# A change to a kernel

A Trainium2 kernel in raw Bass. Each change is traced through the code before it is run; then its result is given, and at the end why.

## The inputs

From the reference program:

~~~python
D_MODEL = 2048
BATCH = 1
SEQ = 256
DEPTH = 1
CONV_WIDTH = D_MODEL // 2
CONV_K = 3
HEAD_DIM = 128
ATTN_WIDTH = D_MODEL // 2
N_HEADS = ATTN_WIDTH // HEAD_DIM
D_FF = 4 * D_MODEL
BLOCK_Q = 128
EPS = 1e-6
SPLIT_SIZES = (CONV_WIDTH, CONV_WIDTH, CONV_WIDTH,
               ATTN_WIDTH, ATTN_WIDTH, ATTN_WIDTH,
               N_HEADS, D_MODEL, D_MODEL)
IN_COLS = sum(SPLIT_SIZES)
SPLIT_POINTS = tuple(int(v) for v in np.cumsum(SPLIT_SIZES)[:-1])
MIX_WIDTH = D_MODEL
ATTN_WIDTH_2 = MIX_WIDTH // 2
ATTN_HEADS = ATTN_WIDTH_2 // HEAD_DIM
POOL_WIDTH = MIX_WIDTH - ATTN_WIDTH_2
POOL_WINDOWS = (2, 4, 8, 16)
POOL_GROUPS = len(POOL_WINDOWS)
POOL_GROUP_WIDTH = POOL_WIDTH // POOL_GROUPS
IN_WIDTH = 3 * ATTN_WIDTH_2 + POOL_WIDTH
MOBA_BLOCK = 256
MOBA_TOPK = 3
Q_CHUNK = 64
REL_BUCKETS = 32
REL_MAX_DIST = 1024
D_FF_2 = 256 * ((8 * D_MODEL // 3 + 255) // 256)
CONV_WIDTH_2 = 3
NEG = -1e30
_drawn_inputs = setup_inputs
def setup_inputs(seed=0):
    out = dict(first_inputs(seed))
    for name, value in second_inputs(seed + 1).items():
        if name != "x":
            out[name + "_2"] = value
    return out
def setup_inputs(seed=0):
    import zlib
    import numpy as np
    out = dict(_drawn_inputs(seed))
    spreads = {}
    factors = {'b_gate': 8.0,
     'g_mlp': 3.001,
     'attn_norm_g_2': 4.535,
     'q_norm_g_2': 8.0,
     'k_norm_g_2': 8.0,
     'ffn_norm_g_2': 4.358,
     'conv_b_2': 8.0}
    for name, (base, spread) in spreads.items():
        noise = np.random.default_rng([zlib.crc32(name.encode()), seed]).standard_normal(out[name].shape)
        drawn = base * np.exp(spread * noise) if base else spread * noise
        out[name] = __import__('jax').numpy.asarray(drawn.astype(out[name].dtype))
    for name, factor in factors.items():
        out[name] = (out[name] * factor).astype(out[name].dtype)
    return out
~~~

## The kernel

This version passes the check below. Parts that the changes do not touch are left out, as marked.

~~~python
import concourse.bass as bass
from concourse import mybir
from contextlib import ExitStack
P = 128
T = 256
D = 2048
NKC = D // P
CW = 1024
FF2 = 5632
FT = FF2 // P
EPS = 1e-6
SCALE = 128.0 ** -0.5
NR = 5
NS = 5
AHEAD = NS - 1
UNIT = 1024
C_ID, C_J, C_TRI, C_ONE, C_M, C_IC = 0, 128, 256, 384, 512, 768
C_N = 832
class Queue:
    def __init__(self, sem):
        self.sem, self.n, self.prog, self.seen = sem, 0, [], {}
    def wait(self, deps):
        for d in deps:
            if d is None:
                continue
            if isinstance(d, list):
                self.wait(d)
                continue
            sem, value = d
            if self.seen.get(id(sem), 0) < value:
                self.seen[id(sem)] = value
                self.prog.append(("wait", sem, value))
    def do(self, method, *args, after=(), inc=True, chain=False, **kw):
        self.wait(after)
        if chain:
            self.wait([self.now])
        self.prog.append(("op", method, args, kw, (self.sem, 1) if inc else None))
        if inc:
            self.n += 1
        return self.now
    def dma(self, method, out, in_, sem, after=(), **kw):
        self.wait(after)
        self.prog.append(("op", method, (out, in_), kw, (sem, 16)))
    def step(self, method, *args, after=(), **kw):
        return self.do(method, *args, after=after, chain=True, **kw)
    @property
    def now(self):
        return (self.sem, self.n)
    def play(self, eng):
        for step in self.prog:
            if step[0] == "wait":
                eng.wait_ge(step[1], step[2])
            else:
                ins = step[1](*step[2], **step[3])
                if step[4]:
                    ins.then_inc(*step[4])
def build(nc, io):
    f32, f32r = mybir.dt.float32, mybir.dt.float32r
    ALU, AF, AX = mybir.AluOpType, mybir.ActivationFunctionType, mybir.AxisListType.X
    add, sub, mul, mx = ALU.add, ALU.subtract, ALU.mult, ALU.max
    ctx = ExitStack()
    with ctx:
        def sb(name, shape, dt=f32, c=ctx):
            return c.enter_context(nc.sbuf_tensor(name, shape, dt))
        def sem(name):
            return ctx.enter_context(nc.semaphore(name))
        RAW = sb("RAW", [P, NR, UNIT])
        WH = sb("WH", [P, NS, UNIT], f32r)
        WL = sb("WL", [P, NS, UNIT], f32r)
        XT = sb("XT", [P, 2, D])
        XHL = sb("XHL", [P, NKC, 2 * T], f32r)
        TA = sb("TA", [P, 4, T])
        TB = sb("TB", [P, 4, 272])
        TC = sb("TC", [P, 4, 272])
        PB = sb("PB", [P, 4, 384])
        PT = sb("PT", [P, 4, 384])
        VEC = sb("VEC", [P, 512])
        CONST = sb("CONST", [P, C_N])
        RB = sb("RB", [P, T])
        SM = sb("SM", [P, 128])
        NC = sb("NC", [P, 64])
        DG = sb("DG", [P, 2, P])
        SQ = sb("SQ", [P, 512])
        with ExitStack() as c:
            Q1 = sb("Q1", [P, 8, T], c=c)
            K1 = sb("K1", [P, 8, T], c=c)
            V1 = sb("V1", [P, 2, 1024], c=c)
            SEL = sb("SEL", [40, 8, P], f32r, c=c)
            CR = sb("CR", [40, T], f32r, c=c)
            LF2 = sb("LF2", [P, 2, 40], c=c)
            FTR = sb("FTR", [16, T], c=c)
        with ExitStack() as c:
            sb("QKpad", [P, 4096], c=c)
            OH = sb("OH", [32, 512], c=c)
            RELT = sb("RELT", [32, 8], c=c)
            ER = sb("ER", [8, 384], c=c)
            VR = sb("VR", [P, 4, P], c=c)
        with ExitStack() as c:
            sb("SQpad", [P, 2048], c=c)
            SQA = sb("SQA", [P, 4, T], c=c)
            SQB = sb("SQB", [P, 4, T], c=c)
        MHL = sb("MHL", [P, NKC, 2 * T], f32r)
        with ExitStack() as c:
            sb("QK2pad", [P, 4096], c=c)
            GF = sb("GF", [P, D], c=c)
        with ExitStack() as c:
            Q2 = sb("Q2", [P, 8, T], c=c)
            K2 = sb("K2", [P, 8, T], c=c)
            V2 = sb("V2", [P, 2, 1024], c=c)
            BIAS = sb("BIAS", [P, 8, T], c=c)
        AHL = sb("AHL", [P, 8, 2 * T], f32r)
        CHL = sb("CHL", [P, 8, 2 * T], f32r)
        PS = ctx.enter_context(nc.psum_tensor("PS", [P, 8, 512], f32))
        ERD = nc.dram_tensor("er_scratch", [8, 384], f32).ap()
        ID = CONST[:, C_ID:C_ID + P]
        ONE = CONST[:, C_ONE:C_ONE + P]
        M = CONST[:, C_M:C_M + T]
        s_raw = [sem(f"s_raw{i}") for i in range(NR)]
        s_x = [sem(f"s_x{i}") for i in range(5)]
        s_id, s_gm = sem("s_id"), sem("s_gm")
        s_vr = sem("s_vr")
        s_const = sem("s_const")
        s_rel = sem("s_rel")
        s_er = sem("s_er")
        s_wp = sem("s_wp")
        s_gf = sem("s_gf")
        s_out = [sem("s_out0"), sem("s_out1")]
        PE = Queue(sem("s_pe"))
        V = Queue(sem("s_dve"))
        A = Queue(sem("s_act"))
        SP = Queue(None)
        mm, tt, ts = nc.tensor.matmul, nc.vector.tensor_tensor, nc.vector.tensor_scalar
        stt = nc.vector.scalar_tensor_tensor
        act = nc.scalar.activation
        def over4(ap, n=4):
            return ap[:, None, :].to_broadcast([P, n, ap.shape[-1]])
        units = []
        w1 = io["w_in"][0]
        w2 = io["w_in_2"][0]
        made = {}
        def stream(w, row0, kcs, col0, ncols, per):
            key = (w.tensor.name, w.offset, row0, tuple(kcs), col0, ncols)
            if key not in made:
                made[key] = []
                for i in range(0, len(kcs), per):
                    r = row0 + kcs[i] * P
                    src = w[r:r + per * P, col0:col0 + ncols].rearrange("(k p) n -> p k n", p=P)
                    units.append((src, per, ncols))
                    made[key].append((len(units) - 1, kcs[i:i + per]))
            return made[key]
        def weight_order():
            k16, k8 = list(range(NKC)), list(range(8))
            def put(w, ks, col, row0=0):
                stream(w, row0, ks, col, 512, 2)
# ... lines 155 to 166 left out
            for g in range(4):
                put(io["w_mix_out"][0], k16, 512 * g)
            for seg in range(4):
                for g in range(4):
                    put(io["w_ff1"][0], k16, 2048 * seg + 512 * g)
                for g in range(4):
                    put(io["w_ff2"][0], k16, 512 * g, 2048 * seg)
            for c in (0, 1024, 512, 1536, 3072, 3584):
                put(w2, k16, c)
# ... lines 176 to 182 left out
            for what, si, g in FFN2:
                if what == "gate":
                    put(io["w_up_2"][0], k16, 512 * g)
                elif what == "val":
                    put(io["w_up_2"][0], k16, FF2 + 512 * g)
                else:
                    g0, g1 = SEGS[si]
                    put(io["w_down_2"][0], list(range(4 * (g1 - g0))), 512 * g, 512 * g0)
# ... lines 191 to 193 left out
        SEGS = ((0, 3), (3, 7), (7, 11))
# ... lines 195 to 203 left out
        WO_ORDER = [8, 9, 10, 11, 0, 1, 2, 3, 12, 13, 14, 15, 4, 5, 6, 7]
        POOL_AT = (8, 14)
# ... lines 206 to 208 left out
        def wview(buf, u):
            _, per, n = units[u]
            return buf[:, u % (NR if buf is RAW else NS), 0:per * n].rearrange("p (k n) -> p k n", k=per)
        def paired(u):
            return WH[:, u % NS, 0:NKC * 16].rearrange("p (k n) -> p k n", k=NKC)
        def load_to(u):
            while state["load"] <= min(u, len(units) - 1):
                i = state["load"]
                SP.dma(nc.sync.dma_start, wview(RAW, i), units[i][0], s_raw[i % NR], after=[raw_free.get(i - NR)])
                state["load"] += 1
        def split_to(u):
# ... lines 220 to 231 left out
        free = [[], []]
# ... lines 233 to 235 left out
        tk = {}
        def later(gen):
            pending.append(gen)
        def pump():
            if pending:
                try:
                    next(pending[0])
                except StopIteration:
                    pending.pop(0)
                    evac_done[0] = V.now
        def flush():
            while pending:
                pump()
        def need(key, d=None):
            d = tk if d is None else d
            while key not in d:
                assert pending, key
                pump()
            return d[key]
        def side():
            s = turn[0]
            while free[s] is None:
                assert pending
                pump()
            PE.wait([free[s]])
            free[s] = None
            return s, 4 * s
        def take():
            s, b = side()
            turn[0] ^= 1
            return s, b
        def feature_item(parts, src, tok, mid=(), small=False):
            s, b = side() if small else take()
            mid = dict(mid)
            for n, (u, kcs, banks, first, last) in enumerate(parts):
                split_to(u)
                PE.wait([split_done[u]])
                h, l = wview(WH, u), wview(WL, u)
                for k, kc in enumerate(kcs):
                    PE.wait([need(kc, tok)])
                    for j, bank in enumerate(banks):
                        st = first and k == 0
                        en = last and k == len(kcs) - 1
                        PE.do(mm, PS[:, b + bank, :], h[:, k, j * P:(j + 1) * P], src[:, kc, :],
                              start=st, stop=False, inc=False)
                        end = j == len(banks) - 1 and k == len(kcs) - 1
                        t = PE.do(mm, PS[:, b + bank, 0:T], l[:, k, j * P:(j + 1) * P], src[:, kc, 0:T],
                                  start=False, stop=en, inc=end)
                hl_free[u] = t
                split_to(u + AHEAD)
                pump()
                pump()
                if n in mid:
                    for fn in mid[n]:
                        fn()
            if not small:
                flush()
            return s, b, t
        def f_item():
            (u, kcs), = stream(w1, 0, ALLK, C0["f"], 8, 16)
            s, b = take()
            split_to(u)
            PE.wait([split_done[u]])
            for kc in kcs:
                t = PE.do(mm, PS[0:16, b, :], paired(u)[:, kc, :], XHL[:, kc, :], start=kc == 0, stop=kc == NKC - 1,
                          inc=kc == NKC - 1)
            hl_free[u] = t
            split_to(u + AHEAD)
            def rest():
                tk["ft"] = V.step(nc.vector.tensor_reduce, FTR[:], PS[0:16, b, :].rearrange("p (h t) -> p t h", h=2),
                                  AX, add, after=[t])
                free[s] = [tk["ft"]]
                yield
            later(rest())
        def wide(w, row0, kcs, col0):
            st = stream(w, row0, kcs, col0, 512, 2)
            return [(u, k, range(4), i == 0, i == len(st) - 1) for i, (u, k) in enumerate(st)]
        def token_item(units_, src, tok, n, mid=(), at=None):
            s, b = at or take()
            mid = dict(mid)
            total = sum(len(k) for _, k in units_)
            seen = 0
            for i, (u, kcs) in enumerate(units_):
                split_to(u)
                PE.wait([split_done[u]])
                h, l = wview(WH, u), wview(WL, u)
                for k, kc in enumerate(kcs):
                    PE.wait([need(kc, tok)])
                    seen += 1
                    for tb in range(2):
                        xh = src[:, kc, tb * P:(tb + 1) * P]
                        xl = src[:, kc, T + tb * P:T + (tb + 1) * P]
                        o = PS[:, b + tb, 0:n]
                        PE.do(mm, o, xh, h[:, k, :], start=seen == 1, stop=False, inc=False)
                        PE.do(mm, o, xh, l[:, k, :], start=False, stop=False, inc=False)
                        t = PE.do(mm, o, xl, h[:, k, :], start=False, stop=seen == total,
                                  inc=tb == 1 and k == len(kcs) - 1)
                hl_free[u] = t
                split_to(u + AHEAD)
                pump()
                pump()
                if i in mid:
                    for fn in mid[i]:
                        fn()
            flush()
            return s, b, t
        def fold(s, b, t):
            a = A.step(nc.scalar.copy, TA[:], PS[:, b:b + 4, T:2 * T], after=[t, evac_done[0]])
            v = V.step(tt, TA[:], TA[:], PS[:, b:b + 4, 0:T], add, after=[a])
            free[s] = [v]
            return v
        def fold_scaled(it, r, rt):
            v = fold(*it)
            yield
            v = V.step(tt, TA[:], TA[:], over4(r), mul, after=[v, rt])
            yield
            return v
        def split4(dst, c0, after, tok):
            a = A.step(act, dst[:, c0:c0 + 4, 0:T], TA[:], AF.Copy, after=after)
            v = V.step(tt, dst[:, c0:c0 + 4, T:2 * T], TA[:], dst[:, c0:c0 + 4, 0:T].bitcast(f32), sub, after=[a])
            for c in range(4):
                tok[c0 + c] = v
        def split_gain(dst, c, src, col, after):
            a = A.do(act, dst[:, c, 0:T], src, AF.Copy, scale=VEC[:, col:col + 1], after=after)
            return V.do(stt, dst[:, c, T:2 * T], src, VEC[:, col:col + 1], dst[:, c, 0:T].bitcast(f32), mul, sub,
                        after=[a])
        def rsqrt(dst, ms, tmp, t):
            a = A.step(act, dst, ms, AF.Ln, after=[t])
            a = A.step(act, dst, dst, AF.Exp, scale=-0.5, after=[a])
            v = V.step(tt, tmp, dst, dst, mul, after=[a])
            yield
            v = V.step(tt, tmp, tmp, ms, mul, after=[v])
            v = V.step(ts, tmp, tmp, -0.5, 1.5, mul, add, after=[v])
            yield
            return V.step(tt, dst, dst, tmp, mul, after=[v])
        SUM1, SUM2 = NC[:, 0:8], NC[:, 8:16]
        MS, MS2, TMP = NC[:, 16:18], NC[:, 18:20], NC[:, 20:22]
        R = {n: NC[:, 24 + 2 * i:26 + 2 * i] for i, n in enumerate(("r1", "r2", "rf", "r3", "r4"))}
        def squares(sums, g, n, t):
            for tb in range(2):
                a = A.step(act, SQ[:, 0:n], XT[:, tb, n * g:n * g + n], AF.Square,
                           accum_out=sums[:, 4 * tb + g:4 * tb + g + 1], after=[t])
            return a
        def mean_square(dst, sums, t, eps, k=4):
            v = V.step(nc.vector.tensor_reduce, dst, sums.rearrange("p (b g) -> p b g", b=2)[:, :, 0:k], AX, add,
                       after=[t])
            return V.step(ts, dst, dst, 1.0 / D, eps, mul, add, after=[v])
        def diagonal(key, t):
            for tb in range(2):
                v = V.step(ts, DG[:, tb, :], ID, R[key][:, tb:tb + 1], None, mul, after=[t, spread_read[0]])
            return v
        def norm_columns(key, skey, k=4):
            t = need(skey)
            def rest():
                v = mean_square(MS, SUM1, t, EPS, k)
                v = yield from rsqrt(R[key], MS, TMP, v)
                tk[key, "column"] = v
                tk[key, "diagonal"] = diagonal(key, v)
                yield
            later(rest())
        spread_read = [None]
        def spread_item(key):
            t = need((key, "diagonal"))
            s, b = side()
            PE.wait([t])
            for tb in range(2):
                e = PE.do(mm, PS[:, b, tb * P:(tb + 1) * P], ONE, DG[:, tb, :], start=True, stop=True, inc=tb == 1)
            spread_read[0] = e
            def rest():
                tk[key] = V.step(nc.vector.tensor_copy, RB[:], PS[:, b, 0:T], after=[e])
                free[s] = [tk[key]]
                yield
            later(rest())
        def split_bank(dst, c, ps, col, after, tok):
            a = [A.do(act, dst[:, c + i, 0:T], ps[:, T * i:T * i + T], AF.Copy, scale=VEC[:, col + i:col + i + 1],
                      after=after) for i in range(2)][-1]
            for i in range(2):
                tok[c + i] = V.do(stt, dst[:, c + i, T:2 * T], ps[:, T * i:T * i + T], VEC[:, col + i:col + i + 1],
                                  dst[:, c + i, 0:T].bitcast(f32), mul, sub, after=[a])
            return tok[c + 1]
        def turn_x_item(g, gain, tok):
            t = need(("x", g))
            s, b = side()
            PE.wait([t])
            for i in range(4):
                for tb in range(2):
                    o = (i % 2) * T + tb * P
                    e = PE.do(nc.tensor.transpose, PS[:, b + i // 2, o:o + P],
                              XT[:, tb, 512 * g + P * i:512 * g + P * i + P], ID, inc=i == 3 and tb == 1)
            def rest():
                for n in range(2):
                    c = 4 * g + 2 * n
                    v = split_bank(XHL, c, PS[:, b + n, :], gain + c, [e], tok)
                    yield
                free[s] = [v]
                tk["turned", g] = v
            later(rest())
        def v_evac(it, key, dst, col0, rc, extra=None):
            s, b, t = it
            for tb in range(2):
                a = A.do(act, dst[:, tb, col0:col0 + 512], PS[:, b + tb, :], AF.Copy, scale=R[rc][:, tb:tb + 1],
                         after=[t, tk[rc, "column"], extra])
            free[s] = [a]
            tk[key] = a
            yield
        def proj_evac(it, key, dst, c0, rkey, scale=1.0, extra=None):
            v = fold(*it)
            yield
            tk[key] = V.step(stt, dst[:, c0:c0 + 4, :], TA[:], scale, over4(RB[:]), mul, mul,
                             after=[v, tk[rkey], extra])
            yield
# ... lines 447 to 465 left out
        def turn_item(key, pkey):
            pt = need(pkey)
            s, b = side()
            PE.wait([pt])
            for h in range(4):
                for dst, src in ((0, 256), (128, 0), (256, 128)):
                    e = PE.do(nc.tensor.transpose, PS[:, b + h, dst:dst + P], PB[:, h, src:src + P], ID,
                              inc=h == 3 and dst == 256)
            pb_free[0] = e
            def rest():
                a = A.step(nc.scalar.copy, PT[:], PS[:, b:b + 4, 0:384], after=[e, pt_free[0]])
                free[s] = [a]
                tk[key] = a
                yield
            later(rest())
        def pv_item(h0, vv, dst, keys, tok):
            after = [need(k) for k in keys]
            s, b = side()
            PE.wait([after])
            for h in range(4):
                c = (h0 + h) * P
                PE.do(mm, PS[:, b + h, 0:T], vv[:, 0, c:c + P], PT[:, h, 0:T], start=True, stop=False, inc=False)
                e = PE.do(mm, PS[:, b + h, P:T], vv[:, 1, c:c + P], PT[:, h, T:384], start=False, stop=True,
                          inc=h == 3)
            pt_free[0] = e
            def rest():
                a = A.step(act, dst[:, h0:h0 + 4, 0:T], PS[:, b:b + 4, 0:T], AF.Copy, after=[e])
                v = V.step(tt, dst[:, h0:h0 + 4, T:2 * T], PS[:, b:b + 4, 0:T],
                           dst[:, h0:h0 + 4, 0:T].bitcast(f32), sub, after=[a])
                free[s] = [v]
                for h in range(4):
                    tok[h0 + h] = v
                yield
            later(rest())
        def residual_evac(it, g, key=None, scaled=None):
            s, b, t = it
            x4 = XT[:, :, 512 * g:512 * g + 512]
            if scaled:
                for tb in range(2):
                    v = V.step(stt, XT[:, tb, 512 * g:512 * g + 512], XT[:, tb, 512 * g:512 * g + 512],
                               R[scaled][:, tb:tb + 1], PS[:, b + tb, :], mul, add,
                               after=[t, tk[scaled, "column"]])
            else:
                v = V.step(tt, x4, x4, PS[:, b:b + 2, :], add, after=[t])
            free[s] = [v]
            tk["x", g] = v
            yield
# ... lines 513 to 516 left out
        xd = io["x"][0].rearrange("(t p) n -> p t n", p=P)
        A.dma(nc.scalar.dma_start, CONST[:, 0:P], io["const"][:, 0:P], s_id)
        A.dma(nc.scalar.dma_start, VR[0:16, 0, :], io["g_mix"].rearrange("a (r c) -> (a r) c", c=P), s_gm)
        x_piece = [0, 1, 2, 2, 3, 3, 4, 4]
        for i, (c0, c1) in enumerate(((0, 256), (256, 512), (512, 1024), (1024, 1536), (1536, 2048))):
            SP.dma(nc.sync.dma_start, XT[:, :, c0:c1], xd[:, :, c0:c1], s_x[i])
        load_to(NR - 1)
        SP.dma(nc.sync.dma_start, CONST[:, P:C_N], io["const"][:, P:C_N], s_const)
        def table(name):
            A.prog.append(("op", nc.scalar.preload_act_table_set, (name,), {}, None))
        LN_EXP, LN, SIG = "natural_log_exp_and_others", "natural_log", "sigmoid_and_others"
        G_MIX, G_MLP, G_FIN, G_AT2, G_FF2, B_GATE, P_SC, Q_G, K_G = 0, 16, 32, 48, 64, 80, 112, 120, 121
        CONV1, CB2 = 128, 152
        def cw2(j, t):
            n = j * 88 + t
            return 256 + n if n < 256 else 240 + n - 256
        def rows(ap):
            return ap.rearrange("a (r c) -> (a r) c", c=P)
        c2 = rows(io["conv_w_2"][0])
        loads = [(16, rows(io["g_mlp"])), (32, io["g_final"].rearrange("(r c) -> r c", c=P)),
# ... lines 537 to 540 left out
        for at, src in loads:
            r = at % P
            SP.dma(nc.sync.dma_start, VR[r:r + src.shape[0], at // P, :], src, s_vr)
        vr_t = (s_vr, 16 * len(loads))
        table(LN_EXP)
        SP.dma(nc.sync.dma_start, SM[:, 64:72], io["b_f"].to_broadcast([P, 8]), s_rel)
        SP.dma(nc.sync.dma_start, RELT[:], io["rel_bias_2"].rearrange("h b -> b h"), s_rel,
              allow_slow_non_contiguous=True)
        SP.dma(nc.sync.dma_start, OH[:], io["onehot"], s_rel)
        rel_t = (s_rel, 48)
        def vec_item():
            s, b = side()
            PE.wait([(s_const, 16), vr_t])
            for g, n in enumerate((122, 120, 128, 128)):
                t = PE.do(nc.tensor.transpose, PS[:, b, g * P:g * P + n], VR[0:n, g, :], ID[0:n, 0:n], inc=g == 3)
            V.step(nc.vector.tensor_copy, VEC[:, 16:122], PS[:, b, 16:122], after=[t])
            V.step(nc.vector.tensor_copy, VEC[:, 128:248], PS[:, b, 128:248])
            v = V.step(nc.vector.tensor_copy, VEC[:, 256:512], PS[:, b, 256:512])
            free[s] = [v]
        ALLK = list(range(NKC))
        K8 = list(range(8))
        xtok = {}
        pend = []
        PE.wait([(s_id, 16)])
        for u in range(8):
            if u == 1:
                PE.wait([(s_gm, 16)])
                t = PE.do(nc.tensor.transpose, PS[:, 7, 0:16], VR[0:16, 0, :], ID[0:16, 0:16])
                gm_t = V.do(nc.vector.tensor_copy, VEC[:, 0:16], PS[:, 7, 0:16], after=[t])
            PE.wait([(s_x[x_piece[u]], 16), gm_t if u == 7 else None])
            for c in range(2):
                for tb in range(2):
                    e = PE.do(nc.tensor.transpose, PS[:, u, c * T + tb * P:c * T + (tb + 1) * P],
                              XT[:, tb, (2 * u + c) * P:(2 * u + c + 1) * P], ID, inc=c == 1 and tb == 1)
            pend.append(e)
        first = wide(w1, 0, ALLK, C0["q"])
        for u in range(8):
            v = split_bank(XHL, 2 * u, PS[:, u, :], G_MIX + 2 * u, [pend[u], gm_t], xtok)
            free[u // 4] = [v]
            if u < NS:
                split_to(u)
        def first_squares():
            for g in range(4):
                tk["sum", 0] = squares(SUM1, g, 512, (s_x[4], 16))
                yield
            tk["sum"] = tk["sum", 0]
        later(first_squares())
        def w1_item(name, half=0, mid=()):
            return feature_item(wide(w1, 0, ALLK, C0[name] + 512 * half), XHL, xtok, mid)
        def rel_item():
            s, b = side()
            PE.wait([rel_t])
            e = PE.do(mm, PS[0:8, b, 0:384], RELT[:], OH[:, 0:384], start=True, stop=True)
            v = V.step(nc.vector.tensor_copy, ER[:], PS[0:8, b, 0:384], after=[e])
            free[s] = [v]
            A.dma(nc.scalar.dma_start, ERD, ER[:], s_er, after=[v])
        er_t = (s_er, 16)
        it = feature_item(first, XHL, xtok, {4: [lambda: norm_columns("r1", "sum")], 7: [lambda: spread_item("r1")]})
        later(proj_evac(it, "q0", Q1, 0, "r1", SCALE))
        it = w1_item("k", 0, {2: [vec_item], 3: [rel_item]})
        later(proj_evac(it, "k0", K1, 0, "r1"))
        V.step(tt, SEL[:], ID[0:40, 0:8, None].to_broadcast([40, 8, P]), ID[0:40, 32:40, None].to_broadcast([40, 8, P]),
               add, after=[(s_id, 16)])
        V.step(tt, SM[0:16, 88:96], ID[0:16, 0:8], ID[0:16, 8:16], add)
        lf_zero = V.step(nc.vector.memset, LF2[:], 0.0)
        f_item()
        Z, AB, MN = SM[:, 40:56], SM[:, 72:88], SM[:, 24:40]
        def log_f_item():
            t = need("ft")
            s, b = side()
            PE.wait([t, lf_zero])
            for tb in range(2):
                e = PE.do(mm, PS[:, b, 8 * tb:8 * tb + 8], FTR[:, tb * P:(tb + 1) * P], SM[0:16, 88:96],
                          start=True, stop=True, inc=tb == 1)
            def rest():
                for tb in range(2):
                    v = V.step(stt, Z[:, 8 * tb:8 * tb + 8], PS[:, b, 8 * tb:8 * tb + 8], R["r1"][:, tb:tb + 1],
                               SM[:, 64:72], mul, add, after=[e, tk["r1", "column"], rel_t])
                free[s] = [v]
                v = V.step(ts, AB, Z, -1.0, None, mul, after=[v])
                v = V.step(tt, AB, AB, Z, mx, after=[v])
                a = A.step(act, AB, AB, AF.Exp, scale=-1.0, after=[v])
                table(LN)
                a = A.step(act, AB, AB, AF.Ln, bias=ONE[:, 0:1], after=[a, (s_const, 16)])
                table(LN_EXP)
                v = V.step(ts, MN, Z, 0.0, None, ALU.min, after=[v])
                yield
                for c in (0, 32):
                    tk["lf"] = V.step(tt, LF2[:, :, c:c + 8], MN.rearrange("p (a h) -> p a h", a=2),
                                      AB.rearrange("p (a h) -> p a h", a=2), sub, after=[v, a])
                yield
            later(rest())
        TRI = CONST[:, C_TRI:C_TRI + P]
        TRI1 = CONST[:, C_TRI:C_TRI + 2 * P]
        def running_item():
            t = need("lf")
            s, b = side()
            PE.wait([t])
            PE.do(mm, PS[:, b, 0:8], TRI, LF2[:, 0, 0:8], start=True, stop=True, inc=False)
            PE.do(mm, PS[:, b, 8:16], ONE, LF2[:, 0, 0:8], start=True, stop=False, inc=False)
            PE.do(mm, PS[:, b, 8:16], TRI, LF2[:, 1, 0:8], start=False, stop=True, inc=False)
            PE.do(mm, PS[0:40, b + 1, 0:T], LF2[:, 0, :], TRI1, start=True, stop=False, inc=False)
            e = PE.do(mm, PS[0:40, b + 1, P:T], LF2[:, 1, :], TRI, start=False, stop=True)
            def rest():
                tk["cq"] = V.step(nc.vector.tensor_copy, SM[:, 40:56], PS[:, b, 0:16], after=[e])
                a = A.step(act, CR[:], PS[0:40, b + 1, 0:T], AF.Copy, scale=-1.0, after=[e])
                tk["cr"] = V.step(stt, CR[32:40, :], PS[32:40, b + 1, 0:T], -1.0, CR[32:40, :].bitcast(f32), mul, sub,
                                  after=[a])
                free[s] = [tk["cr"]]
                yield
            later(rest())
        it = token_item(stream(w1, 0, ALLK, C0["v"], 512, 2), XHL, xtok, 512, {3: [log_f_item], 6: [running_item]})
        later(v_evac(it, "v0", V1, 0, "r1", er_t))
        def taps(src, dst, t, cols, bias):
            for i in range(4):
                w = [VEC[:, c:c + 1] for c in cols[i]]
                if bias is None:
                    a = A.do(act, dst[:, i, :], src[:, i, 2:258], AF.Copy, scale=w[2], after=[t])
                else:
                    a = A.do(act, dst[:, i, :], src[:, i, 2:258], AF.Identity, scale=w[2],
                             bias=VEC[:, bias[i]:bias[i] + 1], after=[t])
            yield
            out = []
            for i in range(4):
                out.append(V.do(stt, dst[:, i, :], src[:, i, 1:257], VEC[:, cols[i][1]:cols[i][1] + 1], dst[:, i, :],
                                mul, add, after=[a]))
            yield
            for i in range(4):
                v = V.do(stt, dst[:, i, :], src[:, i, 0:256], VEC[:, cols[i][0]:cols[i][0] + 1], dst[:, i, :],
                         mul, add, after=[out[i]])
            yield
            return v
        def cc_evac(it):
            v = fold(*it)
            yield
            V.step(tt, TB[:, :, 0:T], TA[:], over4(RB[:]), mul, after=[v])
            yield
        def cv_evac(it, g):
            v = yield from fold_scaled(it, RB[:], tk["r1"])
            v = V.step(tt, TC[:, :, 2:258], TA[:], TB[:, :, 0:T], mul, after=[v])
            yield
            tk["y", g] = yield from taps(TC, TB[:, :, 0:T], v,
                                         [[CONV1 + 8 * j + 4 * g + i for j in range(3)] for i in range(4)], None)
        def cb_evac(it, g):
            v = yield from fold_scaled(it, RB[:], tk["r1"])
            v = V.step(tt, TA[:], TA[:], TB[:, :, 0:T], mul, after=[v, tk["y", g]])
            yield
            split4(CHL, 4 * g, [v], ctok)
        def qk1_item(h0, keys, pkey):
            after = [need(k) for k in keys]
            s, b = side()
            PE.wait([after])
            for h in range(4):
                H = h0 + h
                bk = b + h
                PE.do(mm, PS[:, bk, 0:T], Q1[:, H, P:T], K1[:, H, :], start=True, stop=False, inc=False)
                PE.do(mm, PS[:, bk, 0:T], SEL[:, H, :], CR[:], start=False, stop=True, inc=False)
                PE.do(mm, PS[:, bk, T:384], Q1[:, H, 0:P], K1[:, H, 0:P], start=True, stop=False, inc=False)
                e = PE.do(mm, PS[:, bk, T:384], SEL[:, H, :], CR[:, 0:P], start=False, stop=True, inc=h == 3)
            def rest():
                for h in range(4):
                    H = h0 + h
                    V.do(stt, PB[:, h, 0:T], PS[:, b + h, 0:T], SM[:, 48 + H:49 + H], M, add, add,
                         after=[e, tk["cq"], pb_free[0], V.now])
                    v = V.do(stt, PB[:, h, T:384], PS[:, b + h, T:384], SM[:, 40 + H:41 + H], M[:, P:T], add, add)
                free[s] = [v]
                yield
                yield from softmax(pkey, v)
            later(rest())
        V.step(nc.vector.memset, TC[:, :, 0:2], 0.0)
        atok, ctok, mtok = {}, {}, {}
        def attention1(half, n):
            h0 = 4 * half
            q, k, p, pt, v = (f"{x}{half}" for x in ("q", "k", "p", "pt", "v"))
            return ({n: [lambda: qk1_item(h0, [q, k, "cr", "cq"], p)]}, {6: [lambda: turn_item(pt, p)]},
                    {4: [lambda: pv_item(h0, V1, AHL, [pt, v], atok)]})
        m = attention1(0, 6)
        it = w1_item("cc", 0, m[0])
        later(cc_evac(it))
        it = w1_item("cv", 0, m[1])
        later(cv_evac(it, 0))
        it = w1_item("cb", 0, m[2])
        later(cb_evac(it, 0))
        it = w1_item("q", 1)
        later(proj_evac(it, "q1", Q1, 4, "r1", SCALE))
        it = w1_item("k", 1)
        later(proj_evac(it, "k1", K1, 4, "r1"))
        it = token_item(stream(w1, 0, ALLK, C0["v"] + 512, 512, 2), XHL, xtok, 512)
        later(v_evac(it, "v1", V1, 512, "r1"))
# ... lines 730 to 736 left out
        def gate_evac(it, g, half, dst):
            v = yield from fold_scaled(it, RB[:], tk["r1"])
            for i in range(4):
                c = B_GATE + 16 * half + 4 * g + i
                tk["gate", half] = A.do(act, dst[:, i, 0:T], TA[:, i, :], AF.Sigmoid, bias=VEC[:, c:c + 1], after=[v])
            yield
        def conv_evac(it):
            v = fold(*it)
            yield
            V.step(tt, TB[:, :, 0:T], TB[:, :, 0:T], TA[:], mul, after=[v, tk["gate", 0]])
            yield
        def attn_evac(it, g):
            v = fold(*it)
            yield
            v = V.step(tt, TA[:], TA[:], TC[:, :, 0:T], mul, after=[v, tk["gate", 1]])
            yield
            v = V.step(tt, TA[:], TA[:], TB[:, :, 0:T], add, after=[v])
            yield
            split4(MHL, 4 * g, [v], mtok)
# ... lines 756 to 764 left out
            it = feature_item(wide(io["w_attn_out"][0], 0, K8, 512 * g), AHL, atok)
            later(attn_evac(it, g))
        table(LN_EXP)
        branches_t = it[2]
        xtok = {}
        for g in range(4):
            mid = {3: [lambda: turn_x_item(g - 1, G_MLP, xtok)]} if g else {}
            it = token_item(stream(io["w_mix_out"][0], 0, ALLK, 512 * g, 512, 2), MHL, mtok, 512, mid)
            later(residual_evac(it, g, "sum"))
        def ff_evac(it, g, r, tok):
            v = yield from fold_scaled(it, RB[:], tk[r])
            v = V.step(stt, TA[:], TA[:], 0.0, TA[:], mx, mul, after=[v])
            yield
            split4(MHL, 4 * g, [v], tok)
        def final_evac(it, g):
            s, b, t = it
            x4 = XT[:, :, 512 * g:512 * g + 512]
            v = V.step(tt, x4, x4, PS[:, b:b + 2, :], add, after=[t])
            free[s] = [v]
            yield
            a = squares(SUM1, g, 512, v)
            yield
            v = V.step(tt, x4, x4, GF[:, None, 512 * g:512 * g + 512].to_broadcast([P, 2, 512]), mul,
                       after=[a, (s_gf, 16)])
            tk["x", g] = v
            yield
            tk["sum"] = squares(SUM2, g, 512, v)
            if g == 3:
                tk["both sums"] = tk["sum"]
            yield
        def bias_item():
            s, b = side()
            PE.wait([(s_wp, 16)])
            for h in range(8):
                e = PE.do(mm, PS[:, b + h // 2, (h % 2) * T:(h % 2 + 1) * T], CONST[:, C_J:C_J + P], K2[:, h, :],
                          start=True, stop=True, inc=h == 7)
            def rest():
                tk["bias"] = V.step(tt, BIAS[:], PS[:, b:b + 4, :].rearrange("p a (h t) -> p (a h) t", h=2),
                                    over4(M, 8), add, after=[e])
                free[s] = [tk["bias"]]
                yield
            later(rest())
        nxt = {}
        for seg in range(4):
            utok = {}
            for g in range(4):
                if seg == 1 and g == 0:
                    SP.dma(nc.sync.dma_start, K2[:], bass.AP(ERD.tensor, ERD.offset, [[1, P], [384, 8], [1, T]]), s_wp,
                           after=[er_t, branches_t])
                    SP.dma(nc.sync.dma_start, GF[:], io["g_final"].rearrange("(a n) -> a n", a=1).to_broadcast([P, D]),
                           s_gf)
                mid = {2: [lambda: turn_x_item(3, G_MLP, xtok)], 4: [lambda: norm_columns("r2", "sum")],
                       6: [lambda: spread_item("r2")]} if seg == 0 and g == 0 else {}
                it = feature_item(wide(io["w_ff1"][0], 0, ALLK, 2048 * seg + 512 * g), XHL, xtok, mid)
                later(ff_evac(it, g, "r2", utok))
            for g in range(4):
                mid = {5: [bias_item]} if seg == 1 and g == 0 else {}
                if seg == 3 and g:
                    mid = {5: [lambda: turn_x_item(g - 1, G_AT2, nxt)]}
                it = token_item(stream(io["w_ff2"][0], 2048 * seg, ALLK, 512 * g, 512, 2), MHL, utok, 512, mid)
                later(final_evac(it, g) if seg == 3 else residual_evac(it, g))
        xtok = nxt
        def w2_item(col, mid=()):
            return feature_item(wide(w2, 0, ALLK, col), XHL, xtok, mid)
        TQ = TB[:].rearrange("p a b -> p (a b)")[:, 0:1024].rearrange("p (a b) -> p a b", a=4)
        eps_t = V.step(nc.vector.memset, SM[:, 2:3], EPS)
        def norm2_columns():
            t = need("both sums")
            def rest():
                v = mean_square(MS, SUM1, t, EPS)
                v2 = mean_square(MS2, SUM2, t, 0.0)
                tk["rf", "column"] = v = yield from rsqrt(R["rf"], MS, TMP, v)
                v = V.step(tt, MS2, MS2, R["rf"], mul, after=[v, v2])
                v = V.step(tt, MS2, MS2, R["rf"], mul, after=[v])
                v = V.step(ts, MS2, MS2, EPS, None, add, after=[v])
                yield
                v = yield from rsqrt(R["r3"], MS2, TMP, v)
                v = V.step(tt, R["r3"], R["r3"], R["rf"], mul, after=[v])
                tk["r3", "column"] = v
                tk["r3", "diagonal"] = diagonal("r3", v)
                yield
            later(rest())
        def qk_evac(it, key, dst, c0, sq, extra=None):
            yield from proj_evac(it, key, dst, c0, "r3", extra=extra)
            tk[key, "sq"] = A.step(act, sq[:], dst[:, c0:c0 + 4, :], AF.Square, after=[tk[key], extra])
            yield
        def head_norm(key, sq, dst, c0, gcol):
            t = need((key, "sq"))
            s, b = side()
            PE.wait([t])
            for h in range(4):
                e = PE.do(mm, PS[:, b + h // 2, (h % 2) * T:(h % 2 + 1) * T], ONE, sq[:, h, :], start=True, stop=True,
                          inc=h == 3)
            tk[key, "free"] = e
            def rest():
                ps = PS[:, b:b + 2, :]
                r, tmp = (x[:].rearrange("p (a h) t -> p a (h t)", a=2) for x in (TA, TQ))
                a = A.step(act, r, ps, AF.Ln, scale=1.0 / P, bias=SM[:, 2:3], after=[e, evac_done[0], eps_t])
                a = A.step(act, r, r, AF.Exp, scale=-0.5, after=[a])
                a = A.step(act, tmp, r, AF.Square, after=[a])
                yield
                v = V.step(stt, tmp, ps, P * EPS, tmp, add, mul, after=[a])
                free[s] = [v]
                v = V.step(ts, tmp, tmp, -0.5 / P, 1.5, mul, add, after=[v])
                yield
                v = V.step(tt, TA[:], TA[:], TQ[:], mul, after=[v])
                yield
                tk[key, "n"] = V.step(stt, dst[:, c0:c0 + 4, :], dst[:, c0:c0 + 4, :], VEC[:, gcol:gcol + 1], TA[:],
                                      mul, mul, after=[v])
                yield
            later(rest())
        def qk2_item(h0, keys, pkey):
            after = [need(k) for k in keys]
            s, b = side()
            PE.wait([after])
            for h in range(4):
                H = h0 + h
                PE.do(mm, PS[:, b + h, 0:T], Q2[:, H, P:T], K2[:, H, :], start=True, stop=True, inc=False)
                e = PE.do(mm, PS[:, b + h, T:384], Q2[:, H, 0:P], K2[:, H, 0:P], start=True, stop=True, inc=h == 3)
            def rest():
                V.step(stt, PB[:, :, 0:T], PS[:, b:b + 4, 0:T], SCALE, BIAS[:, h0:h0 + 4, :], mul, add,
                       after=[e, tk["bias"], pb_free[0]])
                v = V.do(stt, PB[:, :, T:384], PS[:, b:b + 4, T:384], SCALE, BIAS[:, h0:h0 + 4, P:T], mul, add)
                free[s] = [v]
                yield
                yield from softmax(pkey, v)
            later(rest())
        def pool_evac(it, i):
            v = fold(*it)
            yield
            v = V.step(tt, TC[:, :, 16:272], TA[:], over4(RB[:]), mul, after=[v, tk["r3"]])
            A.step(nc.scalar.copy, TA[:], TC[:, :, 16:272], after=[v])
            copied = A.now
            V.do(nc.vector.memset, TB[:, :, 0:16], 0.0)
            V.do(nc.vector.memset, TC[:, :, 0:16], 0.0)
            v = V.step(tt, TB[:, :, 16:272], TC[:, :, 16:272], TC[:, :, 15:271], add, after=[v])
            yield
            if i == 0:
                v = V.step(tt, TC[:, 2:4, 16:272], TB[:, 2:4, 16:272], TB[:, 2:4, 14:270], add, after=[v, copied])
                sums = ((0, TB, 2), (2, TC, 4))
            else:
                v = V.step(tt, TC[:, :, 16:272], TB[:, :, 16:272], TB[:, :, 14:270], add, after=[v, copied])
                yield
                v = V.step(tt, TB[:, :, 16:272], TC[:, :, 16:272], TC[:, :, 12:268], add, after=[v])
                yield
                v = V.step(tt, TC[:, 2:4, 16:272], TB[:, 2:4, 16:272], TB[:, 2:4, 8:264], add, after=[v])
                sums = ((0, TB, 8), (2, TC, 16))
            yield
            for j, buf, w in sums:
                k = {2: 0, 4: 1, 8: 2, 16: 3}[w]
                ic = CONST[:, C_IC + 16 * k:C_IC + 16 * k + 16]
                o = TA[:, j:j + 2, :]
                x1 = V.step(tt, buf[:, j:j + 2, 16:32], buf[:, j:j + 2, 16:32], over4(ic, 2), mul, after=[v])
                V.step(stt, o[:, :, 16:T], buf[:, j:j + 2, 32:272], 1.0 / w, o[:, :, 16:T], mul, sub,
                       after=[v, copied])
                x2 = V.step(tt, o[:, :, 0:16], buf[:, j:j + 2, 16:32], o[:, :, 0:16], sub, after=[x1])
                yield
            split4(MHL, 8 + 4 * i, [x2], ptok)
        def pool_parts(i):
            parts = []
            for g in (2 * i, 2 * i + 1):
                (u, _), = stream(io["pool_w_2"][0][g], 0, [0, 1], 0, 256, 2)
                n = g % 2
                parts.append((u, [8 + 2 * g, 9 + 2 * g], [2 * n, 2 * n + 1], True, True))
            return parts
        def pooled(it, i):
            v = fold(*it)
            yield
            for j in range(4):
                t = split_gain(MHL, 8 + 4 * i + j, TA[:, j, :], P_SC + 4 * i + j, [v])
                mtok[8 + 4 * i + j] = t
            yield
        def qk_norm(key, sq, dst, c0, gcol):
            return lambda: head_norm(key, sq, dst, c0, gcol)
# ... lines 939 to 951 left out
        def pool_item(i):
            later(pooled(feature_item(pool_parts(i), MHL, ptok, small=True), i))
        def v2_item(i, mid):
            col = 2048 + 512 * i
            at = POOL_AT[i]
            return token_item(stream(w2, 0, ALLK[:at], col, 512, 2) + stream(w2, 0, ALLK[at:], col, 512, 2), XHL,
                              xtok, 512, {**mid, at // 2 - 1: [lambda: pool_item(i)]})
# ... lines 959 to 971 left out
        def up_taps(it, tile0, dst):
            v = fold(*it)
            yield
            v = V.step(tt, TC[:, :, 2:258], TA[:], over4(RB[:]), mul, after=[v, tk["r4"]])
            yield
            return (yield from taps(TC, dst, v, [[cw2(j, tile0 + i) for j in range(3)] for i in range(4)],
                                    [CB2 + tile0 + i for i in range(4)]))
        def gate2_evac(it, g):
            if g == 0:
                V.step(nc.vector.memset, TC[:, :, 0:2], 0.0)
            v = yield from up_taps(it, 4 * g, TB[:, :, 0:T])
            a = A.step(act, TA[:], TB[:, :, 0:T], AF.Sigmoid, after=[v])
            tk["silu"] = V.step(tt, TB[:, :, 0:T], TB[:, :, 0:T], TA[:], mul, after=[a])
            yield
        def val2_evac(it, g, c0, tok):
            v = yield from up_taps(it, FT + 4 * g, TA[:])
            v = V.step(tt, TA[:], TA[:], TB[:, :, 0:T], mul, after=[v, tk["silu"]])
            yield
            split4(MHL, c0, [v], tok)
        def out_evac(it, g):
            s, b, t = it
            for tb, (q, eng) in enumerate(((A, nc.scalar), (SP, nc.sync))):
                o = XT[:, tb, 512 * g:512 * g + 512]
                v = V.step(tt, o, o, PS[:, b + tb, :], add, after=[t])
                q.dma(eng.dma_start, io["out"][0][tb * P:(tb + 1) * P, 512 * g:512 * g + 512], o, s_out[tb], after=[v])
            free[s] = [v]
            yield
# ... lines 999 to 1016 left out
        assert len(units) == n_units == state["split"]
        SP.wait([(s_out[0], 64), (s_out[1], 64), er_t])
        block = ctx.enter_context(nc.Block())
        @block.sync
        def _(eng):
            SP.play(eng)
        @block.scalar
        def _(eng):
            A.play(eng)
        @block.vector
        def _(eng):
            V.play(eng)
        @block.tensor
        def _(eng):
            PE.play(eng)
_INS = ["x", "g_mix", "w_in", "b_f", "b_gate", "conv_w", "w_conv_out", "w_attn_out", "w_mix_out", "g_mlp", "w_ff1",
# ... lines 1033 to 1054 left out
def kernel(**inputs):
# ... lines 1056 to 1063 left out
    for n, a in src.items():
        arrays[f"in_{n}"] = a
        io[n] = nc.dram_tensor(f"in_{n}", a.shape, _mybir.dt.from_np(a.dtype), kind="ExternalInput").ap()
    io["out"] = nc.dram_tensor("out_y", (1, T, D), _mybir.dt.float32, kind="ExternalOutput").ap()
# ... lines 1068 to 1071 left out
~~~

## The check

Each version is built for the chip and then run in the instruction-level simulator with its race detector on. The run must end, and the outputs must be finite and agree with the reference within bounds. A version can fail by a data race, a semaphore race, a deadlock, NaN or inf, wrong values, a read of memory that it has not written, or a refusal by the build. The simulator fills memory that was never written with NaN and refuses most reads of bytes that still belong to an earlier tile.

## Change 1, to the kernel above

~~~diff
--- before.py
+++ after.py
@@ -86,7 +86,7 @@
             K1 = sb("K1", [P, 8, T], c=c)
             V1 = sb("V1", [P, 2, 1024], c=c)
             SEL = sb("SEL", [40, 8, P], f32r, c=c)
-            CR = sb("CR", [40, T], f32r, c=c)
+            CR = sb("CR", [40, 384], f32r, c=c)
             LF2 = sb("LF2", [P, 2, 40], c=c)
             FTR = sb("FTR", [16, T], c=c)
         with ExitStack() as c:
@@ -111,7 +111,7 @@
         AHL = sb("AHL", [P, 8, 2 * T], f32r)
         CHL = sb("CHL", [P, 8, 2 * T], f32r)
         PS = ctx.enter_context(nc.psum_tensor("PS", [P, 8, 512], f32))
-        ERD = nc.dram_tensor("er_scratch", [8, 384], f32).ap()
+        ERD = nc.dram_tensor("er_scratch", [P, 8, 384], f32).ap()
         ID = CONST[:, C_ID:C_ID + P]
         ONE = CONST[:, C_ONE:C_ONE + P]
         M = CONST[:, C_M:C_M + T]
@@ -593,7 +593,7 @@
             e = PE.do(mm, PS[0:8, b, 0:384], RELT[:], OH[:, 0:384], start=True, stop=True)
             v = V.step(nc.vector.tensor_copy, ER[:], PS[0:8, b, 0:384], after=[e])
             free[s] = [v]
-            A.dma(nc.scalar.dma_start, ERD, ER[:], s_er, after=[v])
+            A.dma(nc.scalar.dma_start, ERD.rearrange("p h n -> h p n"), ER[:, None, :].to_broadcast([8, P, 384]), s_er, after=[v])
         er_t = (s_er, 16)
         it = feature_item(first, XHL, xtok, {4: [lambda: norm_columns("r1", "sum")], 7: [lambda: spread_item("r1")]})
         later(proj_evac(it, "q0", Q1, 0, "r1", SCALE))
@@ -643,9 +643,10 @@
             e = PE.do(mm, PS[0:40, b + 1, P:T], LF2[:, 1, :], TRI, start=False, stop=True)
             def rest():
                 tk["cq"] = V.step(nc.vector.tensor_copy, SM[:, 40:56], PS[:, b, 0:16], after=[e])
-                a = A.step(act, CR[:], PS[0:40, b + 1, 0:T], AF.Copy, scale=-1.0, after=[e])
-                tk["cr"] = V.step(stt, CR[32:40, :], PS[32:40, b + 1, 0:T], -1.0, CR[32:40, :].bitcast(f32), mul, sub,
-                                  after=[a])
+                for c, n in ((0, T), (T, P)):
+                    a = A.do(act, CR[:, c:c + n], PS[0:40, b + 1, 0:n], AF.Copy, scale=-1.0, after=[e])
+                    tk["cr"] = V.do(stt, CR[32:40, c:c + n], PS[32:40, b + 1, 0:n], -1.0,
+                                    CR[32:40, c:c + n].bitcast(f32), mul, sub, after=[a])
                 free[s] = [tk["cr"]]
                 yield
             later(rest())
@@ -691,12 +692,11 @@
             s, b = side()
             PE.wait([after])
             for h in range(4):
+                PE.do(mm, PS[:, b + h, 0:384], SEL[:, h0 + h, :], CR[:], start=True, stop=False, inc=False)
+            for h in range(4):
                 H = h0 + h
-                bk = b + h
-                PE.do(mm, PS[:, bk, 0:T], Q1[:, H, P:T], K1[:, H, :], start=True, stop=False, inc=False)
-                PE.do(mm, PS[:, bk, 0:T], SEL[:, H, :], CR[:], start=False, stop=True, inc=False)
-                PE.do(mm, PS[:, bk, T:384], Q1[:, H, 0:P], K1[:, H, 0:P], start=True, stop=False, inc=False)
-                e = PE.do(mm, PS[:, bk, T:384], SEL[:, H, :], CR[:, 0:P], start=False, stop=True, inc=h == 3)
+                PE.do(mm, PS[:, b + h, 0:T], Q1[:, H, P:T], K1[:, H, :], start=False, stop=True, inc=False)
+                e = PE.do(mm, PS[:, b + h, T:384], Q1[:, H, 0:P], K1[:, H, 0:P], start=False, stop=True, inc=h == 3)
             def rest():
                 for h in range(4):
                     H = h0 + h
@@ -792,25 +792,13 @@
             if g == 3:
                 tk["both sums"] = tk["sum"]
             yield
-        def bias_item():
-            s, b = side()
-            PE.wait([(s_wp, 16)])
-            for h in range(8):
-                e = PE.do(mm, PS[:, b + h // 2, (h % 2) * T:(h % 2 + 1) * T], CONST[:, C_J:C_J + P], K2[:, h, :],
-                          start=True, stop=True, inc=h == 7)
-            def rest():
-                tk["bias"] = V.step(tt, BIAS[:], PS[:, b:b + 4, :].rearrange("p a (h t) -> p (a h) t", h=2),
-                                    over4(M, 8), add, after=[e])
-                free[s] = [tk["bias"]]
-                yield
-            later(rest())
         nxt = {}
         for seg in range(4):
             utok = {}
             for g in range(4):
                 if seg == 1 and g == 0:
-                    SP.dma(nc.sync.dma_start, K2[:], bass.AP(ERD.tensor, ERD.offset, [[1, P], [384, 8], [1, T]]), s_wp,
-                           after=[er_t, branches_t])
+                    SP.dma(nc.sync.dma_start, BIAS[:], bass.AP(ERD.tensor, ERD.offset + P - 1, [[8 * 384 - 1, P], [384, 8], [1, T]]),
+                           s_wp, after=[er_t, branches_t])
                     SP.dma(nc.sync.dma_start, GF[:], io["g_final"].rearrange("(a n) -> a n", a=1).to_broadcast([P, D]),
                            s_gf)
                 mid = {2: [lambda: turn_x_item(3, G_MLP, xtok)], 4: [lambda: norm_columns("r2", "sum")],
@@ -818,7 +806,9 @@
                 it = feature_item(wide(io["w_ff1"][0], 0, ALLK, 2048 * seg + 512 * g), XHL, xtok, mid)
                 later(ff_evac(it, g, "r2", utok))
             for g in range(4):
-                mid = {5: [bias_item]} if seg == 1 and g == 0 else {}
+                if seg == 2 and g == 0:
+                    tk["bias"] = V.step(tt, BIAS[:], BIAS[:], over4(M, 8), add, after=[(s_wp, 16)])
+                mid = {}
                 if seg == 3 and g:
                     mid = {5: [lambda: turn_x_item(g - 1, G_AT2, nxt)]}
                 it = token_item(stream(io["w_ff2"][0], 2048 * seg, ALLK, 512 * g, 512, 2), MHL, utok, 512, mid)
~~~

### Trace

1. Hunks in order.
- `CR` widens from [40,256] to [40,384] f32r, so `LF2` and `FTR` move up 512 B in the first scoped block.
- `ERD` becomes [128,8,384] in DRAM.
- `rel_item`: the store writes 128 copies of `ER` into `ERD`, on `s_er`.
- `running_item.rest`: two Act/DVE pairs fill `CR[:,0:256]` and `CR[:,256:384]` from bank b+1; `A.step`/`V.step` become `A.do`/`V.do`.
- `qk1_item`: the `SEL`·`CR` matmul opens each bank over 0:384, then the QK matmuls accumulate.
- `bias_item` is removed.
- The `s_wp` DMA now targets `BIAS` with a skewed source pattern.
- An in-place `BIAS += M` on VectorE at seg 2, g 0.

2. Layout per partition, as offsets from the base of the scoped blocks, assuming each block restarts there. `Q1` 0–8192, `K1` 8192–16384, `V1` 16384–24576, `SEL` 24576–28672, `CR` 28672–30208, `LF2` 30208–30528, `FTR` 30528–31552. Second block: `OH` 16384–18432, `RELT` 32 B, `ER` 1536 B, `VR` 2048 B, all inside `V1`'s range. `GF` is 16384–24576. Last block: `BIAS` 24576–32768. `MHL` is allocated after the third block closes and before the last two; wherever it lands, the first block's top of 31552 stays below the last block's 32768 extent. If `MHL` starts at the base and pushes the last two blocks up, the first block lies under `MHL` (32768 B) and still fits inside it. Either way no new peak is created.

3. Correction to step 2: `MHL = sb(...)` uses `ctx` after the third block has closed, so a stack allocator puts it at the base, 0–32768. The `GF` and `Q2…BIAS` blocks then begin at 32768. `BIAS` is then 57344–65536, `GF` 49152–57344 (over `V2`), `K2` 40960–49152. The last block also closes before `AHL` and `CHL` (16384 B each) are allocated, so `AHL` is 32768–49152 and `CHL` 49152–65536. This fits the printed waits: the old `K2` load overlaid `AHL` and waited on `branches_t`. `BIAS` overlays the upper half of `CHL`.

4. Does the new `BIAS` DMA overwrite `CHL` while it is still read? `CHL` is written by `split4(CHL, ...)` and read by the conv-out `feature_item` (lines 756–764, left out, inside the same g loop). `branches_t = it[2]` is the TensorE token of the last `w_attn_out` item, which follows in the printed tail of that loop. The Trainium skill's page "TensorE: Matmul & The Clock Gate" states that matmuls complete in program order, so this token covers earlier `CHL` reads, and those reads waited on the `CHL` writers through `need(kc, tok)`. The DMA keeps `after=[er_t, branches_t]`. `GF`, over the lower half of `CHL`, is issued behind the same wait on SP. Closed by that `after`.

5. The `ERD` store. Destination `h p n` has steps [384,8],[3072,128],[1,384]: each element is named once. The source is `ER` with dim 0 = 8 partitions, a step of 0 with count 128, and a contiguous 384. The Trainium skill's page "DMA: Bandwidth & Descriptors" allows a source to repeat, and the zero step moves no partition. There are 1024 runs of 1536 B over at most 8 engines, far below 65,535. It increments `s_er` by 16 once, so `er_t = (s_er, 16)` still matches. `ER` lies under `V1`, and `v_evac(it, "v0", V1, 0, "r1", er_t)` waits for the DMA to finish before anything is written to `V1`.

6. The skewed read. The address is 127 + 3071·p + 384·h + t = 3072·p + 384·h + (127 − p + t).
- p=0: columns 127..382.
- p=64: columns 63..318.
- p=127: columns 0..255.
All lie in 0..383 of copy p, head h, and all were written by step 5. The highest address is 127+3071·127+2688+255 = 393087 < 393216. The old path loaded `K2[p,h,t] = ER[h,p+t]` and multiplied by `CONST[:, C_J:C_J + P]`. If that is the exchange matrix, out[m] = K2[127−m] = ER[h,127−m+t], which is the new index. `shape_constants` is left out, so J's content is not printed; a relative-position bias needs t − m, which the new index gives.

7. Waits removed with `bias_item`: `side()`, TensorE's wait on `(s_wp, 16)`, and `free[s]`. `side()` does not flip `turn`, and nothing now claims that side, so `free[s]` keeps its earlier token for the next `take()`. Was TensorE's `s_wp` wait ordering the old `K2` DMA before later `K2` writes? That DMA no longer exists. The new add waits `after=[(s_wp, 16)]`, and `s_wp` has one increment. `qk2_item` waits on `tk["bias"]`, which is set at seg 2, well before layer 2. The add is [128,8,256] with `over4(M, 8)`, both SBUF from partition 0. `V.step` chains it to the previous vector instruction. SP reaches the DMA in order among the weight loads at seg 1, needing only tokens already passed, so no cycle forms.

8. `running_item.rest`: do ScalarE and VectorE meet in bank b+1? Let A.n = k and V.n = j after `tk["cq"]`.
- Trip (0,256): Act copies `PS[0:40, b+1, 0:256]` to `CR[:,0:256]` after `e`, token k+1. The stt reads `PS[32:40, b + 1, 0:n]` after k+1, token j+1.
- Trip (256,128): `A.do(act, CR[:, c:c + n], PS[0:40, b + 1, 0:n], ..., after=[e])`. `e` is already seen and `do` does not chain, so ScalarE has no wait on j+1. It reads partitions 0..39 of bank b+1 right behind its first copy.
- At that moment VectorE, released by k+1, reads partitions 32..39 of the same bank.
Both touch quadrant 1 (32–63), columns 0:128 shared. The Trainium skill's page "PSUM — Partial Sum Buffer" says two engines on one bank and quadrant at once raise a collision, reads against reads included. In the passing code the single Act read ended before the stt began (`after=[a]`), and `tk["cq"]` reads bank b, a different bank. No line orders the second Act read after the first stt, on any schedule. The first copy's token releases the stt, and the second Act read follows that copy with no wait of its own, so overlap in time is also likely. This is an unordered PSUM bank conflict.

9. SBUF side of the same loop. The two trips write disjoint columns of `CR`, and each stt follows its own Act. Readers wait only on the second `tk["cr"]` (value j+2 of the vector counter, which includes j+1). `free[s]` follows the second stt, which follows k+2. Nothing further here.

10. `qk1_item`. One `start=True` per bank covers 0:384 (384 ≤ 512 columns) on 128 partitions and sets the bits. The two `start=False` matmuls add on 0:256 and 256:384. `CR[:,256:384]` equals the old `CR[:, 0:P]`, so the sums are unchanged apart from order. The printed lines do not show whether two `stop=True` slices after one wide start draw an objection from the builder.

11. Weighing. The DMA patterns and the `BIAS` overlay close on printed lines, with small residual risk of a build refusal. The ScalarE/VectorE pair on bank b+1 in step 8 has no ordering line and comes early, during the first V projection. The forecast is a data race by PSUM bank conflict.

Verdict before the run: it fails with a data race (chance of passing: 17 in 100).

### Result

The version failed with a data race.

~~~text
PsumBankConflict: PSUM bank conflict (core 0): DVE READ(PS) and the earlier Activation READ(PS) both use PSUM bank 1, partitions 32-63, and nothing orders them: the earlier instruction is Activation instruction #64 and engine DVE is only synchronized with Activation instructions through #63.
Prior Instruction I-1924 : ACT Activation out=[dt.float32r@CR_set+256:[[384, 40], [1, 128]]] in=[dt.float32@PS_set+512:[[4096, 40], [1, 128]], 0, -1, 0] func=ActivationFunctionType.Copy  update:S[s_act]++1
Current Instruction I-5340 : DVE TensorScalarPtr wait:S[s_act]>=60 out=[dt.float32r@CR_set+12288:[[384, 8], [1, 256]]] in=[dt.float32@PS_set+131584:[[4096, 8], [1, 256]], -1, dt.float32@CR_set+12288:[[384, 8], [1, 256]]] op0=AluOpType.mult reverse0=False op1=AluOpType.subtract reverse1=False apply_transpose=False is_tensor_scalar_addr=False is_scalar_tensor_tensor=True is_tensor_tensor_scan=False negate_second_output=False  update:S[s_dve]++1
~~~

## Why change 1 failed

Another version passed the same check. Against the failing version:

~~~diff
--- before.py
+++ after.py
@@ -643,8 +643,10 @@
             e = PE.do(mm, PS[0:40, b + 1, P:T], LF2[:, 1, :], TRI, start=False, stop=True)
             def rest():
                 tk["cq"] = V.step(nc.vector.tensor_copy, SM[:, 40:56], PS[:, b, 0:16], after=[e])
-                for c, n in ((0, T), (T, P)):
+                both = ((0, T), (T, P))
+                for c, n in both:
                     a = A.do(act, CR[:, c:c + n], PS[0:40, b + 1, 0:n], AF.Copy, scale=-1.0, after=[e])
+                for c, n in both:
                     tk["cr"] = V.do(stt, CR[32:40, c:c + n], PS[32:40, b + 1, 0:n], -1.0,
                                     CR[32:40, c:c + n].bitcast(f32), mul, sub, after=[a])
                 free[s] = [tk["cr"]]
@@ -695,7 +697,7 @@
                 PE.do(mm, PS[:, b + h, 0:384], SEL[:, h0 + h, :], CR[:], start=True, stop=False, inc=False)
             for h in range(4):
                 H = h0 + h
-                PE.do(mm, PS[:, b + h, 0:T], Q1[:, H, P:T], K1[:, H, :], start=False, stop=True, inc=False)
+                PE.do(mm, PS[:, b + h, 0:T], Q1[:, H, P:T], K1[:, H, :], start=False, stop=False, inc=False)
                 e = PE.do(mm, PS[:, b + h, T:384], Q1[:, H, 0:P], K1[:, H, 0:P], start=False, stop=True, inc=h == 3)
             def rest():
                 for h in range(4):
~~~

The fault is in `running_item.rest`. The changed loop `for c, n in ((0, T), (T, P))` interleaves the two engines. The first `V.do(stt, ...)` waits `after=[a]` on the first copy only. The second `A.do(act, CR[:, c:c + n], PS[0:40, b + 1, 0:n], ..., after=[e])` waits on nothing from VectorE, because its `after` holds only the TensorE token `e`.

The message names this pair. I-1924 writes `CR_set+256` with 128 columns and reads `PS_set+512`, bank 1, over 40 partitions. I-5340 reads `PS_set+131584` = 32·4096 + 512, partition 32 of bank 1, and writes `CR_set+12288` = 32·384 with 256 columns. They share quadrant 32–63. VectorE is synchronized through Activation #63, and the second copy is #64.

The passing kernel had one copy, and the stt waited on it with `after=[a]`. The repair splits the loop into two `for c, n in both` loops, so `a` is the second copy's token and both stt reads follow both ScalarE reads. That is a real ordering, so the fault is cured. The repair's other changed line, `stop=False` in `qk1_item`, orders neither of these reads.

The rule comes from the Trainium skill's page "PSUM — Partial Sum Buffer": two engines on one bank and quadrant at once collide, read against read included, and colliding readers mostly get wrong data. The message agrees. A chip would be harmed whenever the two reads overlap in time (not run).

The trace in hindsight. Step 8 decided it, with the right pair, bank, quadrant and missing wait. Two false steps. Step 8 gave "`do` does not chain" as part of the reason for the missing wait; a chained `A.step` would wait only on ScalarE's own counter (`self.now`), so it would not order the second copy behind VectorE either. Step 2 placed `BIAS` at "24576–32768"; `MHL` (32768 B) is allocated first, which puts `BIAS` at 57344–65536, as step 3 corrected. Both assume a stack allocator. Step 4 rested on the left-out conv-out item, and step 6 on the unprinted content of `C_J`. The result settles step 10's doubt for the builder: the two `stop=True` slices built and the run reached the race. The passing version turns the first of them into `stop=False`, so whether the simulator accepts both is not shown. The passing version keeps the `ERD` store, the skewed read and the `BIAS` add, so steps 4 to 7 hold in the simulator; on a chip, not run. The trace named no second fault.

To carry over. When a ScalarE-then-VectorE evacuation of one PSUM bank is turned into a loop, check that trip n+1's ScalarE read is ordered against trip n's VectorE read wherever their partitions share a quadrant. Two reads of one PSUM bank and quadrant by different engines need ordering as much as a write does.
